# A change to a kernel

A Trainium2 kernel in raw Bass for eight cores. Each change is traced through the code before it is run; then its result is given, and at the end why.

## The inputs

From the reference program:

~~~python
D_MODEL = 1024
BATCH = 8
SEQ = 2048
DEPTH = 1
DEC_BATCH = 16
DEC_SEQ = 16
PAST_LEN = 4096
CHUNK = 64
MIX_WIDTH = D_MODEL
RET_WIDTH = MIX_WIDTH // 2
HG_WIDTH = MIX_WIDTH - RET_WIDTH
RET_HEADS = 4
RET_DK = RET_WIDTH // RET_HEADS
RET_DV = RET_WIDTH // RET_HEADS
HG_HEADS = 4
HG_DK = HG_WIDTH // HG_HEADS
HG_DV = HG_WIDTH // HG_HEADS
IN_WIDTH = 4 * RET_WIDTH + 4 * HG_WIDTH
ROPE_THETA = 10000.0
EPS = 1e-6
kernel_name = "hybrid_retention_hgrn2_stream_step"
def setup_inputs(seed: int = 0) -> dict:
    key = jax.random.key(seed)
    ks = jax.random.split(key, 9)
    x_prompt = jax.random.normal(ks[0], (BATCH, SEQ, D_MODEL), jnp.float32)
    x_sample = jax.random.normal(ks[1], (DEC_BATCH, DEC_SEQ, D_MODEL), jnp.float32)
    state_ret = 0.5 * jax.random.normal(ks[2], (DEPTH, DEC_BATCH, RET_HEADS, RET_DK, RET_DV), jnp.float32)
    state_hgrn = 0.3 * jax.random.normal(ks[3], (DEPTH, DEC_BATCH, HG_HEADS, HG_DK, HG_DV), jnp.float32)
    w_in = jax.random.normal(ks[4], (DEPTH, D_MODEL, IN_WIDTH), jnp.float32) * D_MODEL ** -0.5
    w_out = jax.random.normal(ks[5], (DEPTH, MIX_WIDTH, D_MODEL), jnp.float32) * MIX_WIDTH ** -0.5
    g_pre = 1.0 + 0.05 * jax.random.normal(ks[6], (DEPTH, D_MODEL), jnp.float32)
    g_post = 1.0 + 0.05 * jax.random.normal(ks[7], (DEPTH, D_MODEL), jnp.float32)
    lower_bounds = 0.1 * jax.random.normal(ks[8], (DEPTH + 1, HG_WIDTH), jnp.float32)
    return {"x_prompt": x_prompt, "x_sample": x_sample, "state_ret": state_ret, "state_hgrn": state_hgrn,
            "w_in": w_in, "w_out": w_out, "g_pre": g_pre, "g_post": g_post, "lower_bounds": lower_bounds}
~~~

## The kernel

This version passes the check below. Parts that the changes do not touch are left out, as marked.

~~~python
import sys
import numpy as np
from contextlib import ExitStack
import concourse.bass as bass
import concourse.mybir as mybir
from concourse.bass_utils import run_bass_kernel_spmd
F32 = mybir.dt.float32
BF16 = mybir.dt.bfloat16
ALU = mybir.AluOpType
AF = mybir.ActivationFunctionType
PE, ACT, DVE, POOL, SP = "pe", "act", "dve", "pool", "sp"
ENGS = (PE, ACT, DVE, POOL, SP)
D_MODEL = 1024
SEQ = 2048
DEC_SEQ = 16
PAST_LEN = 4096
EPS = 1e-6
N_CORES = 8
N_BANKS = 8
DMA_RATE = 310.0
DMA_RATE_0 = 230.0
HW_SHARE = 0.45
TR_SHARE = 0.08
class Bank:
    def __init__(self, reserve):
        self.reserve = reserve
        self.idx = 0
class Net:
    def __init__(self):
        self.t = 0.0
        self.queues = ([], [])
        self.coming = []
    def issue(self, t, soft, nbytes, op, tr):
        self.coming.append([max(t, self.t), 0 if soft else 1, float(nbytes), op, tr])
        self.coming.sort(key=lambda x: x[0])
# ... lines 36 to 68 left out
class Sched:
    def __init__(self):
        self.ops = []
        self.last_w = {}
        self.readers = {}
        self.jitter = None
    def op(self, eng, fn, reads=(), writes=(), dma_key=None, deps=()):
        oid = len(self.ops)
        d = set(deps)
        for b in reads:
            w = self.last_w.get(b)
            if w is not None:
                d.add(w)
        for b in writes:
            w = self.last_w.get(b)
            if w is not None:
                d.add(w)
            d.update(self.readers.get(b, ()))
        d.discard(oid)
        self.ops.append(dict(eng=eng, fn=fn, deps=d, dma_key=dma_key, sig=False, sem=None, val=0, line=sys._getframe(1).f_lineno,
                             writes=tuple(writes), banks=[b for b in dict.fromkeys(tuple(reads) + tuple(writes)) if isinstance(b, Bank)]))
        for b in reads:
            self.readers.setdefault(b, []).append(oid)
        for b in writes:
            self.last_w[b] = oid
            self.readers[b] = []
        return oid
    def estimate_costs(self):
        class _Ins:
            def then_inc(self, *a, **k):
                return self
        class _Fake:
            def __init__(self, eng):
                self.eng = eng
                self.cost = 0.0
                self.lat = 0.0
                self.port = False
                self.nbytes = 0
# ... lines 107 to 139 left out
                        nsb = sum(1 for a_ in ins_ if not a_.tensor.name.startswith("bank"))
                        if nsb == 2 or (nsb == 1 and len(ins_) == 1 and name in ("tensor_copy", "tensor_scalar") and
                                        ins_[0].dtype == F32 and not out.tensor.name.startswith("bank")):
# ... lines 143 to 177 left out
    def bank(self, reserve=0):
        v = Bank(reserve)
        return v
    def list_schedule(self):
# ... lines 182 to 204 left out
        for i, o in enumerate(ops):
            prio[i] += o.get("boost", 0.0)
        if self.jitter is not None:
            noise = np.random.RandomState(self.jitter[0]).uniform(-1.0, 1.0, n) * self.jitter[1]
            for i in range(n):
                prio[i] += float(noise[i])
        XLAT = 110.0
        WIN = 300.0
# ... lines 213 to 218 left out
        for i, o in enumerate(ops):
            if ndeps[i] == 0:
                avail[o["eng"]].append(i)
        free_t = {e: 900.0 for e in ENGS}
        cold, port_free = 0.0, 0.0
# ... lines 224 to 226 left out
        def free_bank(v):
            fr = [k for k in range(N_BANKS) if held[k] is None or left[held[k]] == 0]
            if len(fr) <= v.reserve:
                return None
            return min(fr, key=lambda k: (free_at[k], k))
        def landed(until):
            out = net.advance(until)
            for i, t in out:
                o = ops[i]
                t += o["lat"]
                o["t_land"] = t
                for sx in succ[i]:
                    ready_t[sx] = max(ready_t[sx], t + XLAT)
                    ndeps[sx] -= 1
                    if ndeps[sx] == 0:
                        avail[ops[sx]["eng"]].append(sx)
            return len(out)
        while done < n:
# ... lines 245 to 299 left out
            if o["port"]:
                port_free = fin + 40.0
            order[e].append(i)
            done += 1
            dlat = o["lat"]
# ... lines 305 to 313 left out
            for sx in succ[i]:
# ... lines 315 to 318 left out
                if ndeps[sx] == 0:
                    avail[ops[sx]["eng"]].append(sx)
        landed(1e9)
        self.est_makespan = max(max(free_t.values()), max(o.get("t_land", 0.0) for o in ops))
        return order
    def add_fillers(self, order, filler):
# ... lines 325 to 327 left out
        for i, o in enumerate(ops):
            for v in o["banks"]:
                users.setdefault(v, []).append(i)
        held = [None] * N_BANKS
        new = []
        prev_fin = ops[dep_op]["t_fin"] + 400.0
        nfill = [0]
        def put(cnt, deps, k):
            for _ in range(cnt):
                new.append(len(ops))
                ops.append(dict(eng=PE, fn=lambda e: fn(e, k), deps=deps, dma_key=None, sig=False, sem=None, val=0, line=0,
                                writes=(), banks=[], cost=fdur, lat=0.0, nbytes=0))
                nfill[0] += 1
        def done_at(d):
            return ops[d]["t_land"] if ops[d]["dma_key"] is not None else ops[d]["t_fin"]
        def idle_bank(t):
            best = None
            for k in range(N_BANKS):
                u = users[held[k]] if held[k] is not None else []
                f = max([done_at(d) for d in u], default=0.0)
                if f + 300.0 < t and (best is None or f < best[0]):
                    best = (f, k, u)
            return best
        for i in order[PE]:
            o = ops[i]
            gap = o["t_start"] - prev_fin
            if o["t_start"] < t_max:
                if gap > gap_min:
                    bk = idle_bank(prev_fin)
                    if bk is not None:
                        put(int((gap - margin) / fdur), {dep_op} | set(bk[2]), bk[1])
            elif gap > late_min:
                bk = idle_bank(prev_fin)
                if bk is not None:
                    chain = []
                    d = i
                    while True:
# ... lines 365 to 368 left out
                        if done_at(d) < prev_fin:
                            break
                        chain.append(d)
                    put(burst, {dep_op} | set(bk[2]), bk[1])
                    for d in reversed(chain[1:]):
                        put(burst, {dep_op, d} | set(bk[2]), bk[1])
            prev_fin = max(prev_fin, o["t_fin"])
            if o["allocs"] is not None:
                held[o["allocs"].idx] = o["allocs"]
            new.append(i)
        order[PE] = new
        self.n_fillers = nfill[0]
        return order
    def emit(self, nc, stack, reorder=True, filler=None):
# ... lines 383 to 402 left out
        esem = {e: stack.enter_context(nc.semaphore("sem_" + e)) for e in (PE, ACT, DVE, POOL)}
        dsem, dcount = {}, {}
        ecount = {e: 0 for e in ENGS}
        for i, o in enumerate(ops):
            if o["dma_key"] is not None:
                k = o["dma_key"]
                if k not in dsem:
                    dsem[k] = stack.enter_context(nc.semaphore("dsem%d" % len(dsem)))
# ... lines 411 to 440 left out
        def _(e):
            run(e, PE)
        @block.scalar
        def _(e):
            run(e, ACT)
        @block.vector
        def _(e):
            run(e, DVE)
        @block.gpsimd
        def _(e):
            run(e, POOL)
        @block.sync
        def _(e):
            run(e, SP)
def rsl(start, n):
    stop = start - n
    return slice(start, stop if stop >= 0 else None, -1)
def build_nc(limit=None, marks=None):
    nc = bass.Bass("TRN2", target_bir_lowering=False)
    def din(name, shape):
        return nc.dram_tensor(name, list(shape), F32, kind="ExternalInput").ap()
    def dout(name, shape):
        return nc.dram_tensor(name, list(shape), F32, kind="ExternalOutput").ap()
# ... lines 464 to 475 left out
    gl = din("gl", [128, 2, 4])
    yp = dout("yp", [SEQ, D_MODEL])
    ys = dout("ys", [2 * DEC_SEQ, D_MODEL])
    nrp = dout("nrp", [4, 128, 128])
    nhp = dout("nhp", [4, 128, 128])
    nrs = dout("nrs", [2, 4, 128, 128])
    nhs = dout("nhs", [2, 4, 128, 128])
    with ExitStack() as st:
        def sb(name, shape, dt):
            return st.enter_context(nc.sbuf_tensor(name, list(shape), dt))
        LS = 48
        NSLOT = 4
        CW = 129
        Wi = sb("Wi", [128, 8, 4096], BF16)
        Wo = sb("Wo", [128, 8, 1024], BF16)
        gpre = sb("gpre", [128, 1024], F32)
        gpost = sb("gpost", [128, 1024], F32)
        NROT, NQT, NQK = 3, 1, 3
        rot = [sb("rot%d" % i, [128, 192], F32) for i in range(NROT)]
# ... lines 495 to 502 left out
        xs = [sb("xs%d" % i, [128, 1024], F32) for i in range(2)]
        xr = [sb("xr%d" % i, [128, 1024], F32) for i in range(2)]
        xbf = [sb("xbf%d" % i, [128, 1024], BF16) for i in range(2)]
        mhalf = sb("mhalf", [128, 4], F32)
        ssx = sb("ssx", [128, 4], F32)
        rsx = sb("rsx", [128, 4], F32)
        xTs = [sb("xT%d" % i, [128, 8, 512], BF16) for i in range(2)]
        tA = [sb("tA%d" % i, [128, 512], F32) for i in range(2)]
        tB = [sb("tB%d" % i, [128, 512], F32) for i in range(2)]
        NF = 2
# ... lines 513 to 523 left out
        V = [sb("V%d" % i, [128, 1024], BF16) for i in range(NSLOT)]
        gate = [sb("gate%d" % i, [128, 1024], BF16) for i in range(NSLOT)]
        Kth = sb("Kth", [128, 512], BF16)
        AT = sb("AT", [128, 8, 128], BF16)
# ... lines 528 to 532 left out
        ogT = sb("ogT", [128, 8, 128], BF16)
        ss2 = sb("ss2", [128, 2], F32)
        rs2 = sb("rs2", [128, 1], F32)
        psum = [st.enter_context(nc.psum_tensor("bank%d" % i, [128, 512], F32)) for i in range(N_BANKS)]
        def pb(v):
            return psum[v.idx]
        def pbb(v):
            return psum[v.idx][:].bitcast(BF16)
        S = Sched()
        stores = []
        late_dma = []
        warm = sb("warm", [128, 1], F32)
        S.op(DVE, lambda e: e.memset(warm[:], 0.0), writes=["warm"])
        S.op(ACT, lambda e: e.activation(out=warm[:], in_=warm[:], func=AF.Tanh), reads=["warm"], writes=["warm"])
        S.op(POOL, lambda e: e.memset(ident[:], 1.0), writes=["ident"])
# ... lines 548 to 571 left out
        for i in range(NF):
            S.op(POOL, lambda e, i=i: e.memset(fG[i][:, :, CW - 1:CW], 1.0), writes=[("fG", i)])
        gid = S.op(SP, lambda e: e.dma_start(out=gpre[:], in_=g_pre), writes=["gpre"], dma_key="gpre")
        S.ops[gid]["boost"] = 19.5e6
        late_dma.append(S.op(SP, lambda e: e.dma_start(out=gpost[:], in_=g_post), writes=["gpost"], dma_key="gpost"))
        S.op(SP, lambda e: e.dma_start(out=tkT[:], in_=tk), writes=["tk"], dma_key="tk")
        S.op(SP, lambda e: e.dma_start(out=glT[:], in_=gl), writes=["glT"], dma_key="glT")
        S.op(SP, lambda e: e.dma_start(out=lbt[:], in_=lbs.rearrange("p (r h) -> p r h", r=2)), writes=["lbt"], dma_key="lbt")
        LBC = ["lbc0", "lbc1"]
        class Blk:
            pass
        def prompt_block(b):
            k = Blk()
            k.b, k.par, k.L, k.rows, k.nt, k.nch, k.cw, k.cl, k.ti, k.ns = b, b % 2, 128, 128, 512, 4, CW, 128, 0, 4
            k.xT = xTs[k.par]
            k.QT, k.KT = QTh[k.par], KTh[k.par]
            k.sample = False
            return k
        def sample_block():
            k = Blk()
            k.b, k.par, k.L, k.rows, k.nt, k.nch, k.cw, k.cl, k.ti, k.ns = 4, 0, 16, LS, LS, 2, 17, 16, 1, 1
            k.xT = xTs[0]
            k.QT, k.KT = QTh[0], KTh[0]
            k.sample = True
            return k
        nA = [0]
        first_norms = []
        def stage_A(k, j):
            i = nA[0]
            nA[0] += 1
            slot = i % 2
            L = k.rows
            xbuf, xkey = xs[slot], ("xs", slot)
            if i in (2, 3):
                xbuf, xkey = xr[slot], ("xr", slot)
            if k.sample:
                S.op(POOL, lambda e: e.memset(xbuf[0:LS, :], 0.0), writes=[xkey])
                S.op(SP, lambda e: e.dma_start(out=xbuf[0:16, :], in_=xsm[0:16, :]), writes=[xkey], dma_key=("xsm", 0))
                S.op(SP, lambda e: e.dma_start(out=xbuf[32:48, :], in_=xsm[16:32, :]), writes=[xkey], dma_key=("xsm", 1))
            else:
                t0 = (k.b * 4 + j) * 128
                xid = S.op(SP, lambda e: e.dma_start(out=xbuf[:], in_=xp[t0:t0 + 128, :]), writes=[xkey], dma_key=xkey)
                if i < 4:
                    S.ops[xid]["boost"] = 20e6 - 1e6 * i
                elif i < 6:
                    S.ops[xid]["deps"].add(S.last_w[('Wi', 5, 3)])
            n0 = len(S.ops)
            junk, jk = (xbf[slot], [("xbf", slot)]) if i >= 4 else (gate[i], [("gate", i, 0), ("gate", i, 512)])
            sq = i % 4
            S.op(ACT, lambda e: e.activation(out=junk[0:L, :], in_=xbuf[0:L, :], func=AF.Square, scale=1.0 / 32,
# ... lines 622 to 626 left out
            S.op(POOL, lambda e: e.tensor_tensor(out=rsx[0:L, sq:sq + 1], in0=ssx[0:L, sq:sq + 1],
                                                 in1=mhalf[0:L, 0:1], op=ALU.pow),
                 reads=[("ssx", sq), "mhalf"], writes=[("rsx", sq)])
            S.op(DVE, lambda e: e.scalar_tensor_tensor(out=xbf[slot][0:L, :], in0=xbuf[0:L, :], scalar=rsx[0:L, sq:sq + 1],
                                                       in1=gpre[0:L, :], op0=ALU.mult, op1=ALU.mult),
                 reads=[xkey, ("rsx", sq), "gpre"], writes=[("xbf", slot)])
            if i == 3:
                first_norms.append(len(S.ops) - 1)
            if (k.b >= 2 and not k.sample):
                S.op(SP, lambda e: e.dma_start_transpose(out=k.xT[:, :, j * 128:(j + 1) * 128], in_=xbf[slot][:, :]),
                     reads=[("xbf", slot)], writes=[("xT", k.par, j)], dma_key=("xtr", slot))
            else:
                T = S.bank()
                def tr(e):
                    ins = None
                    for kc in range(8):
                        ins = e.transpose(out=pbb(T)[:, kc * L:(kc + 1) * L], in_=xbf[slot][0:L, kc * 128:(kc + 1) * 128],
                                          identity=ident[0:L, 0:L])
                    return ins
                S.op(PE, tr, reads=[("xbf", slot), "ident"], writes=[T, ("xT", k.par, j)])
                S.op(ACT, lambda e: e.activation(out=k.xT[:, :, j * 128:j * 128 + L],
                                                 in_=pbb(T)[:, 0:8 * L].rearrange("p (k l) -> p k l", k=8), func=AF.Copy),
# ... lines 649 to 652 left out
        def WK(seg, q0=0, q1=4, nm="Wi"):
            return [(nm, seg, q) for q in range(q0, q1)]
        def proj_fm(k, col0, seg, claim):
            v = S.bank(reserve=RESP)
            nt = k.nt
            def mm(e):
                ins = None
                for kc in range(8):
                    ins = e.matmul(pb(v)[:, 0:nt], lhsT=Wi[:, kc, col0:col0 + 128], rhs=k.xT[:, kc, 0:nt],
                                   start=(kc == 0), stop=(kc == 7))
                return ins
            S.op(PE, mm, reads=WK(seg) + [("xT", k.par, j) for j in range(k.ns)], writes=[v] + claim)
            return v
        def proj_tm(k, j, seg, claim):
            v = S.bank(reserve=RESP)
            L = k.rows
            parts = 4 if (not k.sample and k.b == 0 and seg < 2) else 1
            for q in range(parts):
                k0, k1 = q * 8 // parts, (q + 1) * 8 // parts
                def mm(e, k0=k0, k1=k1):
                    ins = None
                    for kc in range(k0, k1):
                        ins = e.matmul(pb(v)[0:L, :], lhsT=k.xT[:, kc, j * 128:j * 128 + L], rhs=Wi[:, kc, seg * 512:(seg + 1) * 512],
                                       start=(kc == 0), stop=(kc == 7))
                    return ins
                S.op(PE, mm, reads=WK(seg, k0 // 2, k1 // 2) + [("xT", k.par, j)], writes=[v] + (claim if q == 0 else []))
            return v
        def lb_chain():
            S.op(DVE, lambda e: e.tensor_tensor(out=lbd[:], in0=lbt[:, 0, :], in1=lbt[:, 1, :], op=ALU.subtract),
                 reads=["lbt"], writes=["lbd"], deps=first_norms)
            S.op(ACT, lambda e: e.activation(out=lbd[:], in_=lbd[:], func=AF.Tanh, scale=0.5), reads=["lbd"], writes=["lbd"])
            S.op(DVE, lambda e: e.tensor_scalar(out=lbc[:, 0, :], in0=lbd[:], scalar1=0.25, scalar2=0.75, op0=ALU.mult, op1=ALU.add),
                 reads=["lbd"], writes=["lbc0"])
            S.op(DVE, lambda e: e.tensor_scalar(out=lbc[:, 1, :], in0=lbd[:], scalar1=-0.25, scalar2=0.25, op0=ALU.mult, op1=ALU.add),
                 reads=["lbd"], writes=["lbc1"])
        def set_ret_dec(k):
            for c in range(k.nch):
                S.op(DVE, lambda e, c=c: e.tensor_copy(out=decSs[k.par][:, c, 0:4], in_=glT[:, k.ti, :]),
                     reads=["glT"], writes=[("decS", k.par, c, h) for h in range(4)], deps=first_norms)
        nB = [0]
        def stage_B_hg(k, h):
            f = nB[0] % NF
            nB[0] += 1
            cl, nch, step = k.cl, k.nch, (1 if not k.sample else 2)
            G, R, SQ, IV = fG[f], fR[f], fQ, inv[f]
            def tok(t):
                return t[:, 0:k.nt].rearrange("p (c l) -> p c l", l=cl)[:, ::step, :]
            def pack(t):
                return t[:, 0:nch * cl].rearrange("p (c l) -> p c l", l=cl)
            v = proj_fm(k, 5 * 512 + h * 128, 5, [("fF", f)])
            S.op(ACT, lambda e: e.activation(out=pb(v)[:, 0:k.nt], in_=pb(v)[:, 0:k.nt], func=AF.Tanh, scale=0.5),
                 reads=[v], writes=[v])
            S.op(ACT, lambda e: e.activation(out=pb(v)[:, 0:k.nt], in_=pb(v)[:, 0:k.nt], func=AF.Identity, scale=lbc[:, 1, h:h + 1],
                                             bias=lbc[:, 0, h:h + 1]),
                 reads=[v] + LBC, writes=[v])
            st_ = cl * step
            for c in range(nch):
                S.op(DVE, lambda e, c=c: e.tensor_tensor_scan(out=G[:, c, rsl(cl - 1, cl)], data0=pb(v)[:, rsl(c * st_ + cl - 1, cl)], data1=zer[:, 0:cl],
                                                              initial=1.0, op0=ALU.mult, op1=ALU.add),
                     reads=[v, "zer"], writes=[("fG", f)] if c == 0 else [("fG", f, c)])
            gk = [("fG", f)] + [("fG", f, c) for c in range(1, nch)]
            S.op(DVE, lambda e: e.reciprocal(out=IV[:, 0:nch].unsqueeze(2), in_=G[:, 0:nch, 0:1]),
                 reads=gk, writes=[("inv", f)])
            S.op(ACT, lambda e: e.activation(out=decSs[k.par][:, 0:nch, 4 + h:5 + h], in_=G[:, 0:nch, 0:1], func=AF.Copy),
                 reads=gk, writes=[("decS", k.par, c, 4 + h) for c in range(nch)])
            S.op(POOL, lambda e: e.tensor_tensor(out=(tok(k.KT[:, 0, h, :]) if k.sample else k.KT[:, :, h, :]), in0=G[:, 0:nch, 1:cl + 1],
                                                 in1=G[:, 0:nch, 0:cl], op=ALU.subtract),
                 reads=gk, writes=[("KT", k.par, h)])
            for c in range(nch):
                S.op(DVE, lambda e, c=c: e.tensor_tensor_scan(out=pack(R)[:, c, :], data0=pb(v)[:, c * st_:c * st_ + cl], data1=zer[:, 0:cl],
                                                              initial=IV[:, c:c + 1], op0=ALU.mult, op1=ALU.add),
                     reads=[v, "zer", ("inv", f), ("fF", f)], writes=[("fR", f)] if c == 0 else [("fR", f, c)])
            v2 = proj_fm(k, 4 * 512 + h * 128, 4, ["fQ"])
            S.op(ACT, lambda e: e.activation(out=pack(SQ), in_=tok(pb(v2)), func=AF.Silu),
                 reads=[v2], writes=["fQ"])
            S.op(POOL, lambda e: e.tensor_tensor(out=tok(k.QT[:, h, :]), in0=pack(SQ), in1=pack(R), op=ALU.mult),
                 reads=["fQ", ("fR", f)] + [("fR", f, c) for c in range(1, nch)], writes=[("QT", k.par, h)])
        nT = [0]
        def stage_B_ret(k, j, sl, sq, rs_):
            L = k.rows
            T = S.bank()
            dsts = []
            for which in (0, 1):
                ts = nT[0] % 2
                nT[0] += 1
                v = proj_tm(k, j, which, [("tA", ts), ("tB", ts)] if k.sample or k.b else ["first"])
                cosb = rot[rs_][0:L, 0:64].unsqueeze(1).to_broadcast([L, 8, 64])
                sinb = rot[rs_][0:L, 64:192].rearrange("p (t d) -> p t d", t=2).unsqueeze(1).to_broadcast([L, 4, 2, 64])
                S.op(DVE, lambda e, v=v, ts=ts, cosb=cosb: e.tensor_tensor(out=tA[ts][0:L, :].rearrange("p (a d) -> p a d", d=64),
                                                                           in0=pb(v)[0:L, :].rearrange("p (a d) -> p a d", d=64),
                                                                           in1=cosb, op=ALU.mult),
                     reads=[v, ("rot", rs_)], writes=[("tA", ts)])
                S.op(DVE, lambda e, v=v, ts=ts, sinb=sinb: e.tensor_tensor(out=tB[ts][0:L, :].rearrange("p (h t d) -> p h t d", t=2, d=64),
                                                                           in0=pb(v)[0:L, :].rearrange("p (h t d) -> p h t d", t=2, d=64)[:, :, ::-1, :],
                                                                           in1=sinb, op=ALU.mult),
                     reads=[v, ("rot", rs_)], writes=[("tB", ts)])
# ... lines 749 to 751 left out
                else:
                    dst, dk = Ktr[sl], ("Ktr", sl)
                S.op(POOL, lambda e, ts=ts, dst=dst: e.tensor_tensor(out=dst[0:L, :], in0=tA[ts][0:L, :], in1=tB[ts][0:L, :], op=ALU.add),
                     reads=[("tA", ts), ("tB", ts)], writes=[dk])
                dsts.append((dst, dk))
            if (k.b >= 1 and not k.sample):
                for w_, (dst, dk) in enumerate(dsts):
                    S.op(SP, lambda e, w_=w_, dst=dst: e.dma_start_transpose(out=QKr[sq][:, w_ * 4:w_ * 4 + 4, :], in_=dst[:, :]),
                         reads=[dk], writes=[("QKr", sq, w_)], dma_key=("qtr", sq, w_))
            else:
                def tr(e):
                    ins = None
                    for w_, (dst, dk) in enumerate(dsts):
                        for h in range(4):
                            o = (w_ * 4 + h) * L
                            ins = e.transpose(out=pbb(T)[:, o:o + L], in_=dst[0:L, h * 128:(h + 1) * 128], identity=ident[0:L, 0:L])
                    return ins
# ... lines 769 to 771 left out
        def stage_C(k, j, sl):
            L = k.rows
            for seg, kind, off in ((2, "v", 0), (6, "v", 512), (3, "g", 0), (7, "g", 512)):
                v = proj_tm(k, j, seg, [("V" if kind == "v" else "gate", sl, off)])
                if seg == 2:
                    vd = tkT[0:L, k.ti, 0:4].unsqueeze(2).to_broadcast([L, 4, 128])
                    S.op(DVE, lambda e, v=v, vd=vd: e.tensor_tensor(out=V[sl][0:L, 0:512].rearrange("p (h e) -> p h e", h=4),
                                                                    in0=pb(v)[0:L, :].rearrange("p (h e) -> p h e", h=4),
                                                                    in1=vd, op=ALU.mult),
                         reads=[v, "tk"], writes=[("V", sl, 0)])
                elif kind == "v":
                    S.op(ACT, lambda e, v=v, off=off: e.activation(out=V[sl][0:L, off:off + 512], in_=pb(v)[0:L, :], func=AF.Copy),
                         reads=[v], writes=[("V", sl, off)])
                else:
                    S.op(ACT, lambda e, v=v, off=off: e.activation(out=gate[sl][0:L, off:off + 512], in_=pb(v)[0:L, :], func=AF.Silu),
                         reads=[v], writes=[("gate", sl, off)])
        nD = [0]
        sc0 = [None]
        def stage_D(k, j, sl, sq, states, fresh):
            L = k.rows
# ... lines 792 to 794 left out
            cs = slice(j * 128, j * 128 + L)
            mask = maskS if k.sample else maskT
            for g in range(2):
                hs = range(g * 4, g * 4 + 4)
# ... lines 799 to 809 left out
                for c, (p0, Sst, Sb, kS, kSb) in enumerate(states):
                    if fresh:
                        continue
                    cc = c if k.sample else j
                    S.op(POOL, lambda e, Sst=Sst, cc=cc, g=g, gsl=gsl: e.tensor_tensor(
                        out=Sst[:, gsl].rearrange("p (h e) -> p h e", h=4), in0=Sst[:, gsl].rearrange("p (h e) -> p h e", h=4),
# ... lines 816 to 820 left out
                def sc(e, hs=hs, Kf=Kf, Qf=Qf, vsc=vsc):
                    ins = None
                    for q_, h in enumerate(hs):
                        ins = e.matmul(pb(vsc)[0:L, q_ * L:(q_ + 1) * L], lhsT=Kf(h), rhs=Qf(h), start=True, stop=True)
                    return ins
                scid = S.op(PE, sc, reads=qkk, writes=[vsc, ("AT", g)])
                if g == 0:
# ... lines 828 to 830 left out
                    del late_dma[:]
                S.op(DVE, lambda e, g=g, vsc=vsc: e.tensor_tensor(out=AT[0:L, g * 4:(g + 1) * 4, 0:L],
                                                                  in0=pb(vsc)[0:L, 0:4 * L].rearrange("p (h t) -> p h t", h=4),
                                                                  in1=mask[0:L, 0:L].unsqueeze(1).to_broadcast([L, 4, L]), op=ALU.mult),
                     reads=[vsc, "maskT", "maskS"], writes=[("AT", g)])
                if g == 1:
                    if (k.b >= 1 and not k.sample):
                        S.op(SP, lambda e: e.dma_start_transpose(out=Kth[:, :].rearrange("p (h d) -> p h d", h=4), in_=k.KT[:, j, :, :].rearrange("p h s -> p (h s)")),
                             reads=[("KT", par, h) for h in range(4)], writes=["Kth"], dma_key="ktr")
                    else:
                        T = S.bank()
                        def ktr(e, hs=hs, T=T):
                            ins = None
                            for q_, h in enumerate(hs):
                                ins = e.transpose(out=pbb(T)[0:L, q_ * 128:(q_ + 1) * 128], in_=Kf(h), identity=ident[:])
                            return ins
# ... lines 847 to 850 left out
                def omm(e, hs=hs, vo=vo, Qf=Qf):
                    ins = None
                    for q_, h in enumerate(hs):
                        ins = e.matmul(pb(vo)[0:L, q_ * 128:(q_ + 1) * 128], lhsT=AT[0:L, h, 0:L], rhs=V[sl][0:L, h * 128:(h + 1) * 128],
                                       start=True, stop=fresh)
                        if not fresh:
                            for (p0, Sst, Sb, kS, kSb) in states:
                                cl = k.cl
                                ins = e.matmul(pb(vo)[p0:p0 + cl, q_ * 128:(q_ + 1) * 128], lhsT=Qf(h)[:, p0:p0 + cl],
                                               rhs=Sb[:, h * 128:(h + 1) * 128], start=False, stop=True)
                    return ins
                S.op(PE, omm, reads=[("AT", g), ("V", sl, g * 512)] + [(s[4], g) for s in states] + qkk, writes=[vo] + [("og", vs, h) for h in hs])
                gsl = slice(g * 512, (g + 1) * 512)
                for (p0, Sst, Sb, kS, kSb) in states:
                    vd = S.bank()
                    def dsm(e, hs=hs, vd=vd, p0=p0, Kt=Kt):
                        ins = None
                        p1 = p0 + k.cl
                        for q_, h in enumerate(hs):
                            ins = e.matmul(pb(vd)[:, q_ * 128:(q_ + 1) * 128], lhsT=Kt[p0:p1, q_ * 128:(q_ + 1) * 128],
                                           rhs=V[sl][p0:p1, h * 128:(h + 1) * 128], start=True, stop=True)
                        return ins
                    S.op(PE, dsm, reads=[kkt, ("V", sl, g * 512)], writes=[vd])
                    if not fresh:
                        S.op(DVE, lambda e, vd=vd, Sst=Sst, gsl=gsl: e.tensor_tensor(out=Sst[:, gsl], in0=pb(vd)[:, :], in1=Sst[:, gsl], op=ALU.add),
                             reads=[vd, kS[g], (kSb, g)], writes=[kS[g]])
                    else:
                        S.op(DVE, lambda e, vd=vd, Sst=Sst, gsl=gsl: e.tensor_copy(out=Sst[:, gsl], in_=pb(vd)[:, :]),
                             reads=[vd], writes=[kS[g]])
                for q_, h in enumerate(hs):
                    S.op(ACT, lambda e, q_=q_, h=h, vo=vo: e.activation(out=ogs[vs][0:L, h * 128:(h + 1) * 128], in_=pb(vo)[0:L, q_ * 128:(q_ + 1) * 128],
                                                                        func=AF.Square, scale=128.0 ** -0.5, accum_out=ssq[vs][0:L, h:h + 1]),
                         reads=[vo], writes=[("ssq", vs, h), ("og", vs, h)])
# ... lines 884 to 889 left out
                for q_, h in enumerate(hs):
                    S.op(DVE, lambda e, q_=q_, h=h, vo=vo: e.scalar_tensor_tensor(out=ogs[vs][0:L, h * 128:(h + 1) * 128],
                                                                                 in0=pb(vo)[0:L, q_ * 128:(q_ + 1) * 128],
                                                                                 scalar=rsq[vs][0:L, h:h + 1],
                                                                                 in1=gate[sl][0:L, h * 128:(h + 1) * 128],
                                                                                 op0=ALU.mult, op1=ALU.mult),
                         reads=[vo, ("rsq", vs, g), ("gate", sl, g * 512)], writes=[("og", vs, h)])
            return vs
        def stage_E(k, j, vs):
            L = k.rows
            og = ogs[vs]
            slot = vs
            acc = not k.sample and not (k.b == 3 and j == 3)
            t0 = (k.b * 4 + j) * 128
            if k.sample:
                S.op(POOL, lambda e: e.memset(xr[slot][0:LS, :], 0.0), writes=[("xr", slot)])
                S.op(SP, lambda e: e.dma_start(out=xr[slot][0:16, :], in_=xsm[0:16, :]), writes=[("xr", slot)], dma_key=("xrm", 0), deps=[sc0[0]])
                S.op(SP, lambda e: e.dma_start(out=xr[slot][32:48, :], in_=xsm[16:32, :]), writes=[("xr", slot)], dma_key=("xrm", 1), deps=[sc0[0]])
            elif not acc:
                t0 = (k.b * 4 + j) * 128
                S.op(SP, lambda e: e.dma_start(out=xr[slot][:], in_=xp[t0:t0 + 128, :]), writes=[("xr", slot)], dma_key=("xr", slot),
                     deps=[sc0[0]] + ([S.last_w[("Wi", 7, 3)]] if k.b == 0 else []))
            if (k.b >= 1 and not k.sample and not (k.b == 3 and j == 3)):
                S.op(SP, lambda e: e.dma_start_transpose(out=ogT[:, :, :], in_=og[:, :]), reads=[("og", vs, h) for h in range(8)],
                     writes=["ogT"], dma_key="otr")
            else:
                T = S.bank()
                def tr(e):
                    ins = None
                    for kc in range(8):
                        ins = e.transpose(out=pbb(T)[:, kc * L:(kc + 1) * L], in_=og[0:L, kc * 128:(kc + 1) * 128], identity=ident[0:L, 0:L])
                    return ins
                S.op(PE, tr, reads=[("og", vs, h) for h in range(8)] + ["ident"], writes=[T, "ogT"])
                S.op(ACT, lambda e: e.activation(out=ogT[:, :, 0:L], in_=pbb(T)[:, 0:8 * L].rearrange("p (k l) -> p k l", k=8), func=AF.Copy),
                     reads=[T], writes=["ogT"])
            ybk = []
            for n in range(2):
                y = S.bank(reserve=RESY)
                ybk.append(y)
                def mm(e, n=n, y=y):
                    ins = None
                    for kc in range(8):
                        ins = e.matmul(pb(y)[0:L, :], lhsT=ogT[:, kc, 0:L], rhs=Wo[:, kc, n * 512:(n + 1) * 512],
                                       start=(kc == 0), stop=(kc == 7))
                    return ins
                S.op(PE, mm, reads=["ogT"] + WK(n, nm="Wo"), writes=[y])
                S.op(ACT, lambda e, n=n, y=y: e.activation(out=og[0:L, n * 512:(n + 1) * 512], in_=pb(y)[0:L, :], func=AF.Square, scale=1.0 / 32,
                                                           accum_out=ss2[0:L, n:n + 1]),
                     reads=[y], writes=[("ss2", n)] + [("og", vs, n * 4 + r) for r in range(4)])
                if not acc:
                    S.op(DVE, lambda e, n=n, y=y: e.tensor_tensor(out=pb(y)[0:L, :], in0=pb(y)[0:L, :],
                                                                  in1=gpost[0:L, n * 512:(n + 1) * 512], op=ALU.mult),
                         reads=[y, "gpost", ("ss2", n)], writes=[y])
            S.op(POOL, lambda e: e.tensor_scalar(out=rs2[0:L, :], in0=ss2[0:L, 0:1], scalar1=ss2[0:L, 1:2], scalar2=EPS,
                                                op0=ALU.add, op1=ALU.add), reads=[("ss2", 0), ("ss2", 1)], writes=["rs2"])
            S.op(POOL, lambda e: e.tensor_tensor(out=rs2[0:L, :], in0=rs2[0:L, :], in1=mhalf[0:L, 0:1], op=ALU.pow),
                 reads=["rs2", "mhalf"], writes=["rs2"])
            if acc:
                for n in range(2):
                    S.op(DVE, lambda e, n=n: e.scalar_tensor_tensor(out=xr[slot][0:L, n * 512:(n + 1) * 512], in0=pb(ybk[n])[0:L, :],
                                                                    scalar=rs2[0:L, 0:1], in1=gpost[0:L, n * 512:(n + 1) * 512],
                                                                    op0=ALU.mult, op1=ALU.mult),
                         reads=[ybk[n], "rs2", "gpost"], writes=[("xr", slot) if n == 0 else ("xr1", slot)])
                S.op(POOL, lambda e: e.dma_start(out=xr[slot][:], in_=xp[t0:t0 + 128, :], accum_op=ALU.add),
                     reads=[("xr1", slot)], writes=[("xr", slot)], dma_key=("xacc", slot))
            else:
                for n in range(2):
                    S.op(DVE, lambda e, n=n: e.scalar_tensor_tensor(out=xr[slot][0:L, n * 512:(n + 1) * 512], in0=pb(ybk[n])[0:L, :],
                                                                    scalar=rs2[0:L, 0:1], in1=xr[slot][0:L, n * 512:(n + 1) * 512],
                                                                    op0=ALU.mult, op1=ALU.add),
                         reads=[ybk[n], "rs2", ("xr", slot), ("xr1", slot)], writes=[("xr", slot), ("xr1", slot)])
            if k.sample:
                stores.append(S.op(SP, lambda e: e.dma_start(out=ys[0:16, :], in_=xr[slot][0:16, :]), reads=[("xr", slot), ("xr1", slot)], dma_key=("sts", 0)))
                stores.append(S.op(SP, lambda e: e.dma_start(out=ys[16:32, :], in_=xr[slot][32:48, :]), reads=[("xr", slot), ("xr1", slot)], dma_key=("sts", 1)))
            else:
                stores.append(S.op(SP, lambda e: e.dma_start(out=yp[t0:t0 + 128, :], in_=xr[slot][:]), reads=[("xr", slot), ("xr1", slot)], dma_key=("st", slot)))
        def store_state(dst_r, dst_h, tag, Sbuf, kS):
            for dst, g, nm in ((dst_r, 0, "r"), (dst_h, 1, "h")):
                stores.append(S.op(SP, lambda e, dst=dst, g=g: e.dma_start(out=dst.rearrange("h d e -> d h e"),
                                                                           in_=Sbuf[:, g * 512:(g + 1) * 512].rearrange("p (h e) -> p h e", h=4)),
                                   reads=[kS[g]], dma_key=("sst", tag, nm)))
        RESP, RESY = 3, 1
        blocks = [prompt_block(b) for b in range(4)]
        smp = sample_block()
        ntile = [0]
        def rot_load(rs_, t0):
            rid = S.op(SP, lambda e: e.dma_start(out=rot[rs_][:], in_=rot_p[t0:t0 + 128, :]), writes=[("rot", rs_)], dma_key=("rot", rs_))
            return rid
        def front(k):
            for j in range(k.ns):
                stage_A(k, j)
            if k.b == 0:
                lb_chain()
            if k.sample or k.b < 2:
                set_ret_dec(k)
            if k.sample:
                for i in range(NF):
                    S.op(POOL, lambda e, i=i: e.memset(fG[i][:, 0:2, 16:17], 1.0), writes=[("fG", i)] + [("fG", i, c) for c in range(1, 4)])
                S.op(POOL, lambda e: e.memset(k.QT[:, :, 0:LS], 0.0), writes=[("QT", k.par, h) for h in range(4)])
                S.op(POOL, lambda e: e.memset(k.KT[:, 0, :, 0:LS], 0.0), writes=[("KT", k.par, h) for h in range(4)])
            for h in range(4):
                stage_B_hg(k, h)
        def tile(k, j):
            n = ntile[0]
            ntile[0] += 1
            sl, sq, rs_ = n % NSLOT, n % NQK, n % NROT
            if k.sample:
                S.op(POOL, lambda e: e.memset(rot[rs_][0:LS, :], 0.0), writes=[("rot", rs_)])
                for p0 in (0, 32):
                    S.op(SP, lambda e, p0=p0: e.dma_start(out=rot[rs_][p0:p0 + 16, :], in_=rot_s), writes=[("rot", rs_)], dma_key=("rots", p0))
            else:
                rot_load(rs_, (k.b * 4 + j) * 128)
            stage_B_ret(k, j, sl, sq, rs_)
            stage_C(k, j, sl)
            if k.sample:
                states = []
                for c in range(2):
                    for src, g, nm in ((sret, 0, "r"), (shg, 1, "h")):
                        S.op(SP, lambda e, src=src, g=g, c=c: e.dma_start(out=xs[c][:, g * 512:(g + 1) * 512].rearrange("p (h e) -> p h e", h=4),
                                                                          in_=src[c].rearrange("h d e -> d h e")),
                             reads=[("xs", c)], writes=[("xsS", c, g)], dma_key=("sld", nm, c), deps=S.readers.get(("xs", c), ()))
                    states.append((32 * c, xs[c], xbf[c], (("xsS", c, 0), ("xsS", c, 1)), ("xbf", c)))
            else:
                states = [(0, Sst_p, Sb_p, ("S0", "S1"), "Sb")]
            vs = stage_D(k, j, sl, sq, states, (not k.sample) and k.b == 0 and j == 0)
            if k.sample:
                for c in range(2):
                    store_state(nrs[c], nhs[c], ("s", c), xs[c], states[c][3])
            elif k.b == 3 and j == 3:
                store_state(nrp, nhp, "p", Sst_p, ("S0", "S1"))
            stage_E(k, j, vs)
        for b in range(4):
            front(blocks[b])
            if b == 3:
                for j in range(4):
                    if j == 4:
                        front(smp)
                        tile(smp, 0)
                    tile(blocks[b], j)
                if 4 == 4:
                    front(smp)
                    tile(smp, 0)
            else:
                for j in range(4):
                    tile(blocks[b], j)
        S.op(SP, lambda e: e.nop(), deps=stores)
        def filler_fn(e, k):
            return e.matmul(psum[k][:, 0:128], lhsT=ident[:], rhs=ident[:], start=True, stop=True)
        S.jitter = (3, 500.0)
        S.emit(nc, st, filler=(filler_fn, ident_ready, 700.0, 400.0, 60.0, 16000.0, 1300.0, 6))
    return nc
def _host_tables():
    d = 128
    inv = (1.0 / (np.float32(10000.0) ** (np.arange(0, d, 2, dtype=np.float32) / np.float32(d)))).astype(np.float32)
    def rot(pos):
        ang = (pos.astype(np.float32)[:, None] * inv[None, :]).astype(np.float32)
        c = np.cos(ang).astype(np.float32)
        s = np.sin(ang).astype(np.float32)
        return np.ascontiguousarray(np.concatenate([c, -s, s], axis=1)).astype(np.float32)
    rot_p = rot(np.arange(SEQ, dtype=np.float32))
    rot_s = rot(PAST_LEN + np.arange(DEC_SEQ, dtype=np.float32))
    lg = np.log((1.0 - 2.0 ** (-5.0 - np.arange(4, dtype=np.float32))).astype(np.float32)).astype(np.float64)
    def tok(L):
        t = np.arange(L, dtype=np.float64)
        vdec = np.exp(lg[None, :] * (L - 1.0 - t[:, None])) * (128.0 ** -0.5)
        eps = EPS * np.exp(2.0 * lg[None, :] * (L - 1.0 - t[:, None]))
        return np.concatenate([vdec, eps, np.full((L, 4), EPS)], axis=1)
    tk = np.zeros((128, 2, 12), dtype=np.float64)
    tk[:, 0, :] = tok(128)
    tk[:, 1, 4:] = EPS
    for s0 in (0, 32):
        tk[s0:s0 + 16, 1, :] = tok(16)
    glv = np.stack([np.exp(lg * 128.0), np.exp(lg * 16.0)], axis=0).astype(np.float32)
    gl = np.ascontiguousarray(np.broadcast_to(glv[None], (128, 2, 4))).astype(np.float32)
    return dict(rot_p=rot_p, rot_s=rot_s, tk=tk.astype(np.float32), gl=gl)
_NC_CACHE = {}
def kernel(x_prompt, x_sample, state_ret, state_hgrn, w_in, w_out, g_pre, g_post, lower_bounds):
    f32 = lambda a: np.ascontiguousarray(np.asarray(a, dtype=np.float32))
    x_prompt, x_sample = f32(x_prompt), f32(x_sample)
    state_ret, state_hgrn = f32(state_ret), f32(state_hgrn)
    w_in, w_out, g_pre, g_post, lower_bounds = f32(w_in), f32(w_out), f32(g_pre), f32(g_post), f32(lower_bounds)
    if "nc" not in _NC_CACHE:
        _NC_CACHE["nc"] = build_nc()
        _NC_CACHE["tabs"] = _host_tables()
    nc = _NC_CACHE["nc"]
    tabs = _NC_CACHE["tabs"]
    in_maps = []
    for c in range(N_CORES):
        m = dict(tabs)
        m["xp"] = x_prompt[c]
        m["xsm"] = np.ascontiguousarray(x_sample[2 * c:2 * c + 2].reshape(2 * DEC_SEQ, D_MODEL))
        m["sret"] = np.ascontiguousarray(state_ret[0, 2 * c:2 * c + 2])
        m["shg"] = np.ascontiguousarray(state_hgrn[0, 2 * c:2 * c + 2])
        m["w_in"] = w_in[0]
# ... lines 1084 to 1086 left out
        m["lbs"] = np.ascontiguousarray(lower_bounds.reshape(2, 4, 128).transpose(2, 0, 1)).reshape(128, 8)
        in_maps.append(m)
    res = run_bass_kernel_spmd(nc, in_maps, core_ids=list(range(N_CORES)))
    r = res.results
    y_p = np.stack([r[c]["yp"] for c in range(N_CORES)], axis=0)
    y_s = np.concatenate([r[c]["ys"].reshape(2, DEC_SEQ, D_MODEL) for c in range(N_CORES)], axis=0)
    nrp = np.stack([r[c]["nrp"] for c in range(N_CORES)], axis=0)[None]
    nrs = np.concatenate([r[c]["nrs"] for c in range(N_CORES)], axis=0)[None]
# ... lines 1095 to 1099 left out
~~~

## The check

Each version is built for the chip and then run in the instruction-level simulator with its race detector on. The run must end, and the outputs must be finite and agree with the reference within bounds. A version can fail by a data race, a semaphore race, a deadlock, NaN or inf, wrong values, a read of memory that it has not written, or a refusal by the build. The simulator fills memory that was never written with NaN and refuses most reads of bytes that still belong to an earlier tile.

## Change 1, to the kernel above

~~~diff
--- before.py
+++ after.py
@@ -937,9 +937,10 @@
                                                            accum_out=ss2[0:L, n:n + 1]),
                      reads=[y], writes=[("ss2", n)] + [("og", vs, n * 4 + r) for r in range(4)])
                 if not acc:
-                    S.op(DVE, lambda e, n=n, y=y: e.tensor_tensor(out=pb(y)[0:L, :], in0=pb(y)[0:L, :],
+                    yk, yd = ([("tA", n)], []) if k.sample else ([y], [("ss2", n)])
+                    S.op(DVE, lambda e, n=n, y=y: e.tensor_tensor(out=tA[n][0:L, :] if k.sample else pb(y)[0:L, :], in0=pb(y)[0:L, :],
                                                                   in1=gpost[0:L, n * 512:(n + 1) * 512], op=ALU.mult),
-                         reads=[y, "gpost", ("ss2", n)], writes=[y])
+                         reads=[y, "gpost"] + yd, writes=yk)
             S.op(POOL, lambda e: e.tensor_scalar(out=rs2[0:L, :], in0=ss2[0:L, 0:1], scalar1=ss2[0:L, 1:2], scalar2=EPS,
                                                 op0=ALU.add, op1=ALU.add), reads=[("ss2", 0), ("ss2", 1)], writes=["rs2"])
             S.op(POOL, lambda e: e.tensor_tensor(out=rs2[0:L, :], in0=rs2[0:L, :], in1=mhalf[0:L, 0:1], op=ALU.pow),
@@ -954,13 +955,18 @@
                      reads=[("xr1", slot)], writes=[("xr", slot)], dma_key=("xacc", slot))
             else:
                 for n in range(2):
-                    S.op(DVE, lambda e, n=n: e.scalar_tensor_tensor(out=xr[slot][0:L, n * 512:(n + 1) * 512], in0=pb(ybk[n])[0:L, :],
+                    S.op(DVE, lambda e, n=n: e.scalar_tensor_tensor(out=xr[slot][0:L, n * 512:(n + 1) * 512],
+                                                                    in0=tA[n][0:L, :] if k.sample else pb(ybk[n])[0:L, :],
                                                                     scalar=rs2[0:L, 0:1], in1=xr[slot][0:L, n * 512:(n + 1) * 512],
                                                                     op0=ALU.mult, op1=ALU.add),
-                         reads=[ybk[n], "rs2", ("xr", slot), ("xr1", slot)], writes=[("xr", slot), ("xr1", slot)])
+                         reads=[("tA", n) if k.sample else ybk[n], "rs2", ("xr", slot), ("xr1", slot)], writes=[("xro", slot, n)])
             if k.sample:
-                stores.append(S.op(SP, lambda e: e.dma_start(out=ys[0:16, :], in_=xr[slot][0:16, :]), reads=[("xr", slot), ("xr1", slot)], dma_key=("sts", 0)))
-                stores.append(S.op(SP, lambda e: e.dma_start(out=ys[16:32, :], in_=xr[slot][32:48, :]), reads=[("xr", slot), ("xr1", slot)], dma_key=("sts", 1)))
+                stores.append(S.op(SP, lambda e: e.dma_start(out=ys[0:16, :], in_=xr[slot][0:16, :]), reads=[("xr", slot), ("xro", slot, 0), ("xro", slot, 1)], dma_key=("sts", 0)))
+                stores.append(S.op(SP, lambda e: e.dma_start(out=ys[16:32, :], in_=xr[slot][32:48, :]), reads=[("xr", slot), ("xro", slot, 0), ("xro", slot, 1)], dma_key=("sts", 1)))
+            elif not acc:
+                for n in range(2):
+                    stores.append(S.op(SP, lambda e, n=n: e.dma_start(out=yp[t0:t0 + 128, n * 512:(n + 1) * 512], in_=xr[slot][:, n * 512:(n + 1) * 512]),
+                                       reads=[("xr", slot), ("xro", slot, n)], dma_key=("sth", n)))
             else:
                 stores.append(S.op(SP, lambda e: e.dma_start(out=yp[t0:t0 + 128, :], in_=xr[slot][:]), reads=[("xr", slot), ("xr1", slot)], dma_key=("st", slot)))
         def store_state(dst_r, dst_h, tag, Sbuf, kS):
@@ -1035,7 +1041,7 @@
         S.op(SP, lambda e: e.nop(), deps=stores)
         def filler_fn(e, k):
             return e.matmul(psum[k][:, 0:128], lhsT=ident[:], rhs=ident[:], start=True, stop=True)
-        S.jitter = (3, 500.0)
+        S.jitter = (246, 400.0)
         S.emit(nc, st, filler=(filler_fn, ident_ready, 700.0, 400.0, 60.0, 16000.0, 1300.0, 6))
     return nc
 def _host_tables():
~~~

### Trace

1. The diff, hunk by hunk.
 - Hunk 1a: in `stage_E`, the gpost product of a non-accumulating tile goes to `tA[n][0:L, :]` for the sample. Prompt tile b=3, j=3 keeps the in-place form. The sample keys become reads `[y, "gpost"]` and writes `[("tA", n)]`, so the `("ss2", n)` read is gone.
 - Hunk 1b: the final `scalar_tensor_tensor` reads `tA[n]` for the sample. On both non-accumulating tiles it now writes the key `("xro", slot, n)` instead of `("xr", slot), ("xr1", slot)`.
 - Hunk 1c: the two sample stores read `("xr", slot)` and both `xro` keys. The last prompt tile is stored as two 512-column halves under DMA keys `("sth", n)`. Accumulating tiles keep the full store.
 - Hunk 2: `S.jitter` goes from `(3, 500.0)` to `(246, 400.0)`, which changes priorities only.

2. Which tiles reach the changed code? `acc = not k.sample and not (k.b == 3 and j == 3)`. Prompt tiles 0 to 14 have acc true and keep their ops. Tile 15 (b=3, j=3) has acc false with sample false. Tile 16 is the sample, with L = 48. In program order the sample comes last, since the branch `if j == 4` is never taken for j in 0..3.

3. Are the new operands legal? `tA` is `[128, 512]` F32 in SBUF, and `tA[n][0:48, :]` is 48 x 512, matching `pb(y)[0:48, :]` and `gpost[0:48, n * 512:(n + 1) * 512]`. The vector product has one PSUM input and one SBUF input, which is within the limit of one PSUM tensor input. The second op reads `tA[n]` and `xr[slot]`, both in SBUF and both starting at partition 0, with `rs2[0:48, 0:1]` as the scalar. All start in the same quadrant. No allocation is added.

4. Who last used `tA[0]` and `tA[1]`? In `stage_B_ret`, `nT` rises by two a tile, so which=0 takes ts=0 and which=1 takes ts=1. The DVE writes `("tA", ts)`, and the POOL add reads `("tA", ts), ("tB", ts)`. The sample's `stage_B_ret` is recorded before its `stage_E`, so when the product writes `("tA", n)`, `d.update(self.readers.get(b, ()))` adds the POOL add, and the last writer is added too. No later tile writes `tA`. Any other use would have to be in lines left out; none is printed.

5. Is the new read of `tA` ordered after its write? The final op reads `[("tA", n), "rs2", ...]`, and `last_w[("tA", n)]` is the product of the same n. Both are DVE ops, and a same-engine read after write needs its dependency. It is recorded; how `run` turns it into a wait is left out. Element coverage is complete: 48 rows and 512 columns are written, then read.

6. The y banks in the sample. `ybk[n]` is written by eight matmuls, read by the ACT Square, and read by the DVE product. Previously the DVE product wrote y, so it took the Square from `readers[y]` as well as `("ss2", n)`. With y only read and `yd` empty, its dependencies are the matmul, gpost's load and the `tA` users. Does anything printed order ACT and DVE on that bank? Nothing printed does: the product can start as soon as the matmul group ends, together with the Square. Both are reads, so the bytes are unchanged and no memory hazard in the ordinary sense exists.

7. Is the overlap a bank conflict? The Trainium skill's PSUM page says two engines on one bank and quadrant collide on silicon, reads against reads included, and that colliding reads may return wrong data. On silicon this is therefore a real hazard. The check is a simulator with a race detector, and nothing printed states that it rejects two reads of one bank. The left-out parts of `emit` and `list_schedule` might add bank ordering, but that cannot be assumed. The place stays open as a possible B.

8. Are bank lifetimes still right? Both sample readers carry y in `reads`, hence in `banks`. The final op no longer touches y: its `in0` expression takes `tA[n]` when `k.sample` holds, and its key agrees. An early release of y after the product and the Square is consistent with the accesses. Fillers take all `users` of the held bank as dependencies, which covers both readers.

9. Tile 15: the product writes y with reads `[y, "gpost", ("ss2", n)]`, exactly as before. The final op reads `ybk[n]`, whose last writer is that product. It also reads `("xr", slot)`, last written by the xp load. Op n=0 writes columns 0..511 and op n=1 writes 512..1023. The old form chained n=1 after n=0 through shared keys; the halves are disjoint, so losing that chain costs nothing.

10. Do the half stores wait for the right writer? Store n=0 reads `("xro", slot, 0)` and moves columns 0..511; store n=1 reads `("xro", slot, 1)` and moves 512..1023. Each names its own producer, captured by `n=n`. The variable `t0` is `(3*4+3)*128 = 1920`, so rows 1920..2047 are inside SEQ. The two DRAM ranges are disjoint. Both stores are appended to `stores`, so the last `nop` depends on them.

11. Could a later write of `xr[slot]` miss the in-place update, now hidden under `xro`? The sample's memset and loads write `("xr", slot)`. The final ops and the stores of tile 15 all read `("xr", slot)`, so even on the same slot the memset would pick them up as readers. After the sample nobody writes `xr`. In `stage_A` the `xr` buffers serve only i = 2 and 3.

12. The sample's xr: the memset covers rows 0..47, and the loads of rows 0..15 and 32..47 follow through the same key in order. The final op reads `("xr", slot)`, whose last writer is the second load, which itself follows the first. The stores read rows 0..15 and 32..47 only after both `xro` writers, because both keys are listed.

13. Semaphores: `("sth", 0)` and `("sth", 1)` are fresh keys, each used once, so each gets its own semaphore and never has two transfers in flight. Printed keys number some tens, with weight keys left out; two more fit on any plausible count.

14. Jitter: `list_schedule` adds noise to `prio`, while readiness comes from `ndeps`. A new order can expose a missing edge but cannot by itself create a cycle over recorded dependencies. The edges checked in steps 4, 5, 10 and 11 hold on any order. Most of the scheduler's main loop is left out.

15. Weighing: every data edge of the moved product, the split update and the split stores is recorded. The riskiest access is the sample's unordered ACT and DVE read of one y bank. As a data hazard it closes, since neither op writes y (`writes=yk` is `[("tA", n)]`). As a bank collision it remains possible if the detector counts read against read. The forecast is a pass, with B as the main alternative.

Verdict before the run: it passes the check (chance of passing: 70 in 100).

### Result

The version failed with a data race.

~~~text
PsumBankConflict: PSUM bank conflict (core 0): Activation READ(bank0) and the earlier DVE READ(bank0) both use PSUM bank 0, partitions 0-31, and nothing orders them: the earlier instruction is DVE instruction #518 and engine Activation is only synchronized with DVE instructions through #513.
Prior Instruction I-4457 : DVE TensorTensor out=[dt.float32@tA0_set:[[512, 48], [1, 512]]] in=[dt.float32@bank0_set:[[512, 48], [1, 512]], dt.float32@gpost_set:[[1024, 48], [1, 512]]] op=AluOpType.mult  update:S[sem_dve]++1
Current Instruction I-3527 : ACT Activation out=[dt.bfloat16@og0_set:[[1024, 48], [1, 512]], dt.float32@ss2_set:[[2, 48], [1, 1]]] in=[dt.float32@bank0_set:[[512, 48], [1, 512]], 0, 0.03125, 0] func=ActivationFunctionType.Square  update:S[sem_act]++1
~~~

## Trying a fix

Steps 6 and 7 found it: on the sample, `yd` is empty, so DVE #518 reads bank0 into `tA0` while the ACT Square reads bank0, and ACT is synchronized only through DVE #513. Restoring the `("ss2", n)` read orders the product after the Square and keeps `tA`.

~~~diff
--- before.py
+++ after.py
@@ -938,5 +938,5 @@
                      reads=[y], writes=[("ss2", n)] + [("og", vs, n * 4 + r) for r in range(4)])
                 if not acc:
-                    yk, yd = ([("tA", n)], []) if k.sample else ([y], [("ss2", n)])
+                    yk, yd = [("tA", n)] if k.sample else [y], [("ss2", n)]
                     S.op(DVE, lambda e, n=n, y=y: e.tensor_tensor(out=tA[n][0:L, :] if k.sample else pb(y)[0:L, :], in0=pb(y)[0:L, :],
                                                                   in1=gpost[0:L, n * 512:(n + 1) * 512], op=ALU.mult),
~~~

The Square writes `("ss2", n)` before the product is recorded, so the product gains a dependency on it for both n, whatever order the jitter gives. The final sample op stays off PSUM, and the other printed pairs of ACT and DVE ops that only read one bank are ordered through `rs2` or `rsq`. The edge points backward in program order, so it adds no cycle. The residual risk is another unordered pair under the new jitter or in left-out lines, hidden by this stop. Chance of passing: 90 in 100.

The patched version passed the check.

The run confirms that the restored `("ss2", n)` edge cures the fault with jitter 246 kept; the patched version was not run on a chip. It gives up only the overlap of the Square and the product, and keeps `tA`, the `xro` keys and the half stores, none tested alone. The forecast's ordering "through `rs2` or `rsq`" is likely for `rsq`, whose writer is in left-out lines.

## Why change 1 failed

`Sched.op` makes edges from last writers and, for a write, from readers, so two ops that only read a bank get none. The Trainium skill's PSUM page decides the case: two engines on one bank and quadrant at the same time collide, reads included. Before the change, the product's write of y and its read of `("ss2", n)` each tied it to the Square. A chip would be exposed too, with wrong data possible for the readers.

The trace in hindsight. Step 6 found the pair, and step 7 cited the page rule that makes it a fault, then left it open because "nothing printed states that it rejects two reads of one bank". The check as printed does not say whether its detector counts two reads, but the rule that step 7 cited covers them, so the missing edge was a fault by that rule. Step 15 closed the place as a data hazard with "neither op writes y", which answers byte hazards and not bank access; it kept the bank collision only as a possibility and still forecast a pass.

The printed code gave a further sign. The old product read `("ss2", n)`, although it used no value from `ss2`. A key read without a use of its value can be there for order, and here the order was with the Square.

The data edges traced for `tA`, `xro` and the half stores are consistent with the patched version, which keeps them and passed.

To carry over. When a change turns an in-place PSUM update into a read, or drops a key whose value the op never uses, check that every other engine reading that bank is still ordered with it, since two engines' reads of one bank and quadrant collide when they overlap in time.
